# A change to a kernel

A Trainium2 kernel in raw Bass. Each change is traced through the code before it is run; then its result is given, and at the end why.

## The inputs

From the reference program:

~~~python
D_MODEL = 1024
BATCH = 1
SEQ = 256
DEPTH = 2
GRID_W = 64
CTX_LEN = 256
RMS_EPS = 1e-6
ROPE_BASE = 10000.0
FNET_GROUPS = 4
FNET_GROUP_DIM = 64
FNET_WIDTH = FNET_GROUPS * FNET_GROUP_DIM
NA_HEADS = 12
NA_HEAD_DIM = 64
NA_WIDTH = NA_HEADS * NA_HEAD_DIM
NA_KH = 8
NA_KW = 16
NA_KEYW = 2 * NA_KW
NA_NCB = GRID_W // NA_KW
AB_IN = FNET_WIDTH + 3 * NA_WIDTH
AB_OUT = FNET_WIDTH + NA_WIDTH
RET_HEADS = 4
RET_DK = D_MODEL // RET_HEADS
RET_DV = 2 * RET_DK
RET_QK = RET_HEADS * RET_DK
RET_V = RET_HEADS * RET_DV
RET_IN = 2 * RET_QK + 2 * RET_V
RET_CHUNK = 128
N_EXPERTS = 16
N_GROUPS = 4
EXPERTS_PER_GROUP = N_EXPERTS // N_GROUPS
TOP_K = 2
D_EXPERT = D_MODEL // 2
DEPTH_2 = 1
EPS = 1e-6
ATTN_GROUPS = ((128, 1), (512, 4), (2048, 16))
N_GROUPS_2 = 3
HEADS_PER_GROUP = 8
HEAD_DIM = 64
ATTN_WIDTH = HEADS_PER_GROUP * HEAD_DIM
N_ATTN_HEADS = N_GROUPS_2 * HEADS_PER_GROUP
ATTN_QKV_COLS = N_GROUPS_2 * 3 * ATTN_WIDTH
NUM_BUCKETS = 32
REL_MAX_DISTANCE = 1024
def setup_inputs(seed=0):
    out = dict(first_inputs(seed))
    for name, value in second_inputs(seed + 1).items():
        if name != "x":
            out[name + "_2"] = value
    return out
def setup_inputs(seed=0):
    import zlib
    import numpy as np
    out = dict(_drawn_inputs(seed))
    spreads = {}
    factors = {'na_rpb': 8.0,
     'norm_w_2': 3.946,
     'q_norm_w_2': 8.0,
     'k_norm_w_2': 8.0,
     'rel_bias_2': 3.478,
     'lb_fwd_2': 3.077,
     'lb_bwd_2': 3.207,
     'hg_norm_w_2': 8.0}
    for name, (base, spread) in spreads.items():
        noise = np.random.default_rng([zlib.crc32(name.encode()), seed]).standard_normal(out[name].shape)
        drawn = base * np.exp(spread * noise) if base else spread * noise
        out[name] = jnp.asarray(drawn.astype(out[name].dtype))
    for name, factor in factors.items():
        out[name] = (out[name] * factor).astype(out[name].dtype)
    return out
~~~

## The kernel

This version passes the check below. Parts that the changes do not touch are left out, as marked.

~~~python
from contextlib import ExitStack
import numpy as np
import concourse.bass as bass
from concourse import mybir
F32 = mybir.dt.float32
BF16 = mybir.dt.bfloat16
F32R = mybir.dt.float32r
I32 = mybir.dt.int32
U32 = mybir.dt.uint32
ALU = mybir.AluOpType
ACT = mybir.ActivationFunctionType
AX = mybir.AxisListType
P = 128
D = 1024
KT = D // P
SEQ = 256
T = 2 * SEQ
CTX, LAT = slice(0, SEQ), slice(SEQ, T)
# ... lines 19 to 30 left out
EXPERTS = 16
# ... lines 32 to 49 left out
B_MOE0 = B_ADA2 + 5
B_RET = B_MOE0 + 48
# ... lines 52 to 54 left out
B_IB = B_MOE1 + 48
B_Z1 = B_IB + 2
# ... lines 57 to 138 left out
def build(nc, w_all, h0, smalls, rpb, cst_d, ca_d, cb_d, cc_d, sel_d, toep_d, xtok_d, y_d, out_d):
    ctx = ExitStack()
    with ctx:
        def sb(name, cols):
            return ctx.enter_context(nc.sbuf_tensor(name, [P, cols], F32))
        def sem(name):
            return ctx.enter_context(nc.semaphore(name))
        ps = ctx.enter_context(nc.psum_tensor("ps", [P, 8, 512], F32))
        with nc.sbuf_tensor("ring", [P, SLOTS * BLK], F32) as ring:
            pass
        ring_r = ctx.enter_context(nc.sbuf_tensor("ring_r", [P, SLOTS * BLK], F32R))
        with nc.sbuf_tensor("hT", [P, KT * T], F32) as hT_:
# ... lines 151 to 153 left out
        with nc.sbuf_tensor("XT", [P, KT * T], F32) as XT_:
            pass
        XT = XT_[:, :].rearrange("p (k t) -> p k t", k=KT)
        XT_lo = ctx.enter_context(nc.sbuf_tensor("XT_lo", [P, KT * T], F32R))[:, :].rearrange("p (k t) -> p k t", k=KT)
# ... lines 158 to 162 left out
        inv_rms = sb("inv_rms", T)
        tiny = sb("tiny", 64)
        eps_col, eps2_col = tiny[:, 32:33], tiny[:, 34:35]
# ... lines 166 to 168 left out
        with nc.sbuf_tensor("arena", [P, 30400], F32) as arena:
            pass
        with nc.sbuf_tensor("arena_r", [P, 30400], F32R) as arena_r:
            pass
        with nc.sbuf_tensor("below_lo", [P, 6144], F32), nc.sbuf_tensor("last_lo", [P, 4096], F32R) as last_lo:
            pass
        with nc.sbuf_tensor("reto_xs", [P, 4096], F32R) as reto_xs, nc.sbuf_tensor("below_g", [P, 10240], F32), \
                nc.sbuf_tensor("reto_los", [P, 4096], F32R) as reto_los:
# ... lines 177 to 193 left out
        def as_f32(rounded):
            return rounded.bitcast(F32)
# ... lines 196 to 231 left out
        cg = area(1024, 8192).rearrange("p (w t c) -> p w t c", w=2, t=4)
        last_hot = area(29056, 512).rearrange("p (t s) -> p t s", t=4)
        last_sel = area_r(29568, 512)
        last_y = [area_r(at, 1024) for at in (13312, 12288)]
# ... lines 236 to 238 left out
        last_gate = rt2[:, 452:453]
# ... lines 240 to 290 left out
        tok_row = ctx.enter_context(nc.sbuf_tensor("tok_row", [P, 8], I32))
# ... lines 292 to 301 left out
        nm_sq, nm_ms, nm_std, nm_tmp, nm_x = map(sem, ("nm_sq", "nm_ms", "nm_std", "nm_tmp", "nm_x"))
# ... lines 303 to 315 left out
        xt_mm, xt_ev, x_st, sel_rdy, pos_mm, full_rdy, slots_rdy, ix_mm, ix_rdy = map(sem, (
            "xt_mm", "xt_ev", "x_st", "sel_rdy", "pos_mm", "full_rdy", "slots_rdy", "ix_mm", "ix_rdy"))
        f_x, f_xa, f_xd, f_u1, f_u3, f_s, f_h, f_ht, f_he, f_d, f_ya, f_hh, f_cmb, f_cT = map(sem, (
            "f_x", "f_xa", "f_xd", "f_u1", "f_u3", "f_s", "f_h", "f_ht", "f_he", "f_d", "f_ya", "f_hh", "f_cmb", "f_cT"))
# ... lines 320 to 322 left out
        xg_ld, y_st = ([[sem(f"{n}{i}{j}") for j in range(2)] for i in range(2)] for n in ("xg_ld", "y_st"))
        c_ld = [sem(f"c_ld{i}") for i in range(3)]
        low_ld = [sem(f"low_ld{i}") for i in range(2)]
        low_rdy, ly_hi, ly_lo = map(sem, ("low_rdy", "ly_hi", "ly_lo"))
# ... lines 327 to 347 left out
        def squares_of(i):
            if i == 1:
                return area(0, 4096).rearrange("p (k t) -> p k t", k=KT)
            return XT[:, :, CTX] if i == 4 else XT[:, :, slice(*NORM_COLS[i])]
        def tile_ld(layer):
            return ((c_ld[0], 0), (xg_ld[0][0], 112), (xg_ld[0][1], 128), (c_ld[2], 0)) if layer == 0 else \
                ((c_ld[1], 0), (xg_ld[1][0], 112))
# ... lines 355 to 358 left out
        def na_q(seg, q):
            return slice(seg * SEQ + q * P, seg * SEQ + (q + 1) * P)
        def half(h):
            return slice(HD * (h % 2), HD * (h % 2) + HD)
# ... lines 363 to 379 left out
        def mix_half(j):
            return j % 4, slice(4 * (j // 4), 4 * (j // 4) + 4)
# ... lines 382 to 403 left out
        g_hi, g_lo = hT_r[:, :, CTX], last_lo[:, 0:2048].rearrange("p (k t) -> p k t", k=KT)
        at_hi, at_lo = XT_lo[:, 0:4, CTX], XT_lo[:, 4:KT, CTX]
        zg_hi, zg_lo = hT_r[:, :, CTX], last_lo[:, 2048:4096].rearrange("p (k t) -> p k t", k=KT)
# ... lines 407 to 446 left out
        def z_piece(p):
            if p < 8:
                return B_IB + p // 4, p % 4, True, area_r((3072, 4096, 7168, 26304)[p] if p < 4 else 14336 + 1024 * (p % 4), 1024)
            if p < 56:
# ... lines 451 to 453 left out
                return B_Z1 + (p - 8) // 4, p % 4, False, area_r(at, 1024)
# ... lines 455 to 488 left out
        def _(sp):
            sp.dma_start(sm[:, :], smalls).then_inc(ld_sm, 16)
            sp.dma_start(hT[:, 0:4], h0[:, 0:4]).then_inc(ld_h, 16)
            sp.dma_start(hT[:, 4:KT], h0[:, 4:KT]).then_inc(ld_h2, 16)
# ... lines 493 to 499 stand in the diff
                    with sp.Fori(0, EXPERTS - 1) as e:
                        for j in range(3):
                            sp.wait_ge(w_free[(n + j) % SLOTS], e + freed_before(n + j))
                            sp.dma_start(slot(n + j), w_all[e * 3 + (n + j)]).then_inc(w_full[(n + j) % SLOTS], 16)
                    n += 3 * (EXPERTS - 1)
                    continue
                if n - SLOTS in mod_blocks:
                    sp.wait_ge(mr_mm, mod_blocks.index(n - SLOTS) + 1)
                else:
                    sp.wait_ge(w_free[n % SLOTS], freed_before(n))
                if n in holds:
                    sp.wait_ge(*holds[n])
                sp.dma_start(slot(n), w_all[n]).then_inc(w_full[n % SLOTS], 16)
                n += 1
            for a, b in ((0, 4), (4, 7), (7, KT)):
                sp.wait_ge(yo_ev, b)
                sp.dma_start(out_d[:, a:b], XT[:, a:b, LAT]).then_inc(out_done, 16)
            sp.wait_ge(out_done, 48)
        @block.gpsimd
        def _(pool):
            def gather(layer):
                nt = 4 if layer == 0 else 2
                pool.wait_ge(ix_rdy, 2 * layer + 1)
                pool.wait_ge(x_st, 64 if layer == 0 else 96)
                for e in range(1, EXPERTS):
                    if e == 2:
                        pool.wait_ge(ix_rdy, 2 * layer + 2)
                    if e >= 2:
# ... lines 528 to 538 stand in the diff
            def ungather(layer):
                pool.dma_start(sel[0:EXPERTS], sel_d).then_inc(ld_sel[layer], 16)
                pool.sem_inc(*((c_ld[2], 16) if layer == 0 else (xg_ld[1][0], 128)))
            pool.wait_ge(mod_ready, 2)
# ... lines 543 to 555 left out
            for i, (hp, q) in enumerate(AT_PAIRS):
                if i >= 4:
                    pool.wait_ge(sx_neg, AT0 + i - 3)
                for e in range(2):
                    pool.dma_start(bias2[i % 4][:, e].rearrange("p (g k) -> p g k", g=AT_G), bass.AP(
# ... lines 561 to 563 left out
        def _(pe):
# ... lines 565 to 599 left out
            def norm_sum(i, k, first=0, weight=ones, bank=7):
# ... lines 601 to 603 left out
                if k == KT - 1:
                    last.then_inc(nm_ms, 1)
# ... lines 606 to 679 left out
            def routed(layer):
# ... lines 681 to 684 left out
                base = B_MOE0 if layer == 0 else B_MOE1
# ... lines 686 to 696 left out
                def pick_rows():
# ... lines 698 to 703 left out
                    last.then_inc(f_x, 1)
# ... lines 705 to 710 left out
                def quarter(e, j, n, q, to, ks, cols, first, final, done=None):
                    quarter_wait(e, n, q)
                    for i, k in enumerate(ks):
                        for m, (x, w) in enumerate(((x_hi, w_hi), (x_lo, w_hi), (x_hi, w_lo))):
                            last = nc.tensor.matmul(to, x[:, j, k], w[:, q, i * cols:(i + 1) * cols],
                                                    start=(first and i == 0 and m == 0), stop=(final and i == len(ks) - 1 and m == 2))
                    last.then_inc(split_used if done is None else done, 1)
                def turn_rows(e, j, half_e):
                    pe.wait_ge(xg_ld[layer][j], half_e * 16 + 16 * j)
# ... lines 720 to 724 left out
                    last.then_inc(f_x, 1)
# ... lines 726 to 729 left out
                def turn(e, j, first, last_e, half_e):
# ... lines 731 to 760 left out
                    for k in range(4):
# ... lines 762 to 764 left out
                        for n in range(2):
                            cols = slice(n * 512, (n + 1) * 512)
# ... lines 767 to 788 left out
                for t in range(nt):
                    pe.wait_ge(f_cmb, 4 * layer + t + 1)
                    for m in range(4):
                        turn_tile(t, m)
                for m in range(KT):
# ... lines 794 to 797 left out
                    if m % 4 == 0:
                        pe.wait_ge(ly_lo, 2 * layer + m // 4 + 1)
# ... lines 800 to 1113 left out
            def gla_scores(h):
# ... lines 1115 to 1119 left out
                for d in range(2):
                    for c in range(NCH):
                        t = slice(c * CH, (c + 1) * CH)
# ... lines 1123 to 1131 left out
                for j in range(2):
                    for d in range(2):
                        pair = slice(64 * j, 64 * j + 64)
# ... lines 1135 to 1174 left out
            def spread_heads(v):
# ... lines 1176 to 1179 left out
                rows = slice(32 * (v % 4), 32 * (v % 4) + 32)
# ... lines 1181 to 1196 left out
            for b in range(10):
                for hf in range(2):
# ... lines 1199 to 1201 left out
                    if b < 7:
                        for m in range(2):
                            if 1 <= 2 * u + m <= 4:
                                gla_spread(2 * u + m - 1)
                            elif 2 * u + m == 5:
# ... lines 1207 to 1229 left out
            def last_tile(p, out, x_hi, x_lo, first_x=None, tile=slice(0, P)):
# ... lines 1231 to 1278 left out
            for m in range(8):
                if m >= 3:
                    pe.wait_ge(ya_ev, m - 2)
                last_tile(8 + m // 2, ps[:, 4 + m % 3, 0:SEQ], at_hi, at_lo, LO_AT if m == 0 else None,
                          slice(m % 2 * P, m % 2 * P + P)).then_inc(ya_mm, 1)
# ... lines 1284 to 1288 left out
        def _(act):
            def z_split(p):
                n, q, turned, buf = z_piece(p)
                if q == 0:
                    act.wait_ge(w_full[n % SLOTS], 16 * (n // SLOTS + 1))
                if z_free(p):
                    act.wait_ge(*z_free(p))
                nc.scalar.activation(z_hi(p), z_part(p, ring), ACT.Copy).then_inc(dw_hi, 1)
            def table(func):
                nc.scalar.activation(tiny[:, 36:37], eps_col, func)
# ... lines 1299 to 1301 left out
            def norm_root(i):
                a, b = NORM_COLS[i]
                act.wait_ge(nm_ms, i + 1)
                nc.scalar.activation(inv_rms[:, 0:b - a], ps[:, 7, 0:b - a], ACT.Sqrt, bias=eps2_col if i == 4 else eps_col,
# ... lines 1306 to 1314 stand in the diff
                part = XT[:, k, seg * SEQ:(seg + 1) * SEQ]
                for dst in (to[:, k], part)[:2 if both else 1]:
                    last = nc.scalar.activation(dst, part, ACT.Identity, scale=gains[:, i, k, seg:seg + 1],
                                                bias=modc[:, i // 2, 24 * (i % 2) + k, seg:seg + 1])
                last.then_inc(nm_x, 1)
            def norm_out(i):
                a, b = NORM_COLS[i]
                act.wait_ge(mod_ready, (2, 4, 4, 5)[i])
                for n, k in enumerate(ROUTER_K[i // 2]):
                    act.wait_ge(nm_tmp, NORM_AT[i] + n + 1)
                    for seg in range(1) if i == 1 and k % 2 else range(a // SEQ, 2):
                        part = XT[:, k, seg * SEQ:(seg + 1) * SEQ]
                        last = nc.scalar.activation(part, part, ACT.Identity, scale=gains[:, i, k, seg:seg + 1],
                                                    bias=modc[:, i // 2, 24 * (i % 2) + k, seg:seg + 1])
                    last.then_inc(nm_x, 1)
            def router(layer):
# ... lines 1331 to 1334 left out
                for tt in range(nt):
# ... lines 1336 to 1342 left out
                    act.dma_start(xtok_d[tt * P:(tt + 1) * P], xtok[:, tt]).then_inc(x_st, 16)
# ... lines 1344 to 1348 left out
            def ret_split(p):
                n = B_RET + p // 4
                if p % 4 == 0:
                    act.wait_ge(w_full[n % SLOTS], 16 * (n // SLOTS + 1))
                if ret_free(p):
                    act.wait_ge(*ret_free(p))
                nc.scalar.activation(ret_hi(p), part_of(n, p % 4, p // 4 in RET_V, ring), ACT.Copy).then_inc(dw_hi, 1)
            def routed(layer):
# ... lines 1357 to 1360 left out
                gmin = rt2[:, 344:344 + nt]
                base = B_MOE0 if layer == 0 else B_MOE1
                def copy_rows(e, j):
                    act.wait_ge(f_x, e + (c + 1))
                    nc.scalar.activation(x_hi[:, j], ps[:, 0:2, :].rearrange("p b (k s) -> p (b k) s", k=4), ACT.Copy).then_inc(f_xa, 1)
                def split(e, n, qs):
                    b = base + n
                    for q in qs:
# ... lines 1369 to 1372 left out
                        elif n == 2 and q % 2:
                            act.wait_ge(f_u3, e * 2 + (2 * c + 1 + q // 2))
                        elif q < 3:
                            act.wait_ge(split_used, e * 8 + (8 * c + (1, 4, 7)[n] + (q // 2 if n == 2 else q)))
                        elif layer or not isinstance(e, int) or e:
# ... lines 1378 to 1384 left out
                def last_hi():
                    act.wait_ge(ix_rdy, 2 * layer + 2)
                    for n in range(2):
                        nc.scalar.activation(last_y[0][:, n * 512:(n + 1) * 512], ps[:, 5 + n, :], ACT.Copy,
                                             scale=last_gate).then_inc(ly_hi, 1)
                    act.sem_inc(f_ya, 1)
                def lower_rows(ts):
                    act.wait_ge(low_ld[layer], 16 * nt)
                    for t in ts:
                        nc.scalar.activation(cg[:, 1, t], cg[:, 1, t], ACT.Copy, scale=gmin[:, t:t + 1]).then_inc(low_rdy, 1)
                def turn(e, j, first, last_e, half_e):
# ... lines 1396 to 1399 left out
                    if first and j == 0:
                        act.wait_ge(x_st, 64 if layer == 0 else 96)
                    hidden_hi(e, 0)
                    split(e, 2, (3,))
                    hidden_hi(e, 1)
# ... lines 1405 to 1413 stand in the diff
                    if last_e:
                        last_hi()
                        return
                    nc.scalar.activation(ey[:, j], ps[:, 5:7, :].rearrange("p b c -> p (b c)"), ACT.Copy).then_inc(f_ya, 1)
                    act.wait_ge(f_ya, e + (c + 1))
                    act.dma_start(y_d[bass.ds(e * P, P)], ey[:, j]).then_inc(y_st[layer][j], 16)
                split(0, 0, range(4))
                copy_rows(0, 0)
                for j in range(2):
                    turn(j, j, True, False, 0)
                with act.Fori(1, EXPERTS // 2 - 1) as i:
                    for j in range(2):
# ... lines 1426 to 1441 stand in the diff
                              (ly_hi, 2), (low_rdy, 4 if layer == 0 else 2)):
                    act.sem_inc(s_, n)
                nt = 4 if layer == 0 else 2
                act.wait_ge(gb_mm, GB * layer + 1)
# ... lines 1446 to 1450 left out
                if layer == 0:
                    for p in range(4):
                        ret_split(p)
                act.wait_ge(res_done, 2 * layer + 2)
                if layer == 1:
                    for p in range(4):
                        z_split(p)
# ... lines 1458 to 1486 left out
            def bias_rows(r, kr):
                act.dma_start(bias_na[(r % 2) * GRID_W:(r % 2 + 1) * GRID_W, r // 2, :, (ROWS - 1 - kr) * GRID_W:(ROWS - kr) * GRID_W],
                              bass.AP(tensor=rpb.tensor,
                                      offset=(kr - r + NA_KH - 1) * RPB_W + NA_KW - GRID_W,
                                      ap=[[1, GRID_W], [RPB_HEAD, NA_H], [1, GRID_W]])).then_inc(ld_rpb, 16)
            table(ACT.Sqrt)
# ... lines 1493 to 1500 left out
            for k in range(KT):
                act.wait_ge(mod_ready, 1 + k // 4)
                act.wait_ge(nm_tmp, k + 1)
                for seg in range(2):
                    toks = slice(seg * SEQ, (seg + 1) * SEQ)
                    last = nc.scalar.activation(mix_x[:, k, toks], XT[:, k, toks], ACT.Identity, scale=gains[:, 0, k, seg:seg + 1],
                                                bias=modc[:, 0, k, seg:seg + 1])
# ... lines 1508 to 1517 left out
            for u in range(22):
# ... lines 1519 to 1521 left out
                elif u < 14:
                    dst = qkT[:, u - 2, :]
                elif u < 18:
# ... lines 1525 to 1527 left out
                nc.scalar.activation(dst, ps[:, u % 4, 0:(256 if 14 <= u < 18 else 512)], ACT.Copy,
                                     scale=-0.125 if 2 <= u < 8 else 1.0).then_inc(mx_ev, 1)
                if u < 14:
                    mix_split(u + 5)
                elif u == 17:
# ... lines 1533 to 1555 left out
            for i in range(len(NA_PAIRS) + 2):
# ... lines 1557 to 1564 left out
                if i < len(NA_PAIRS):
# ... lines 1566 to 1569 left out
                    for e in range(2):
                        last = nc.scalar.activation(probs0[:, i % 2, e, 0:nk], ps[:, 2 * (i % 2) + e, 0:nk], ACT.Exp, scale=-1.0,
                                                    bias=stat[:, 8 * i + e:8 * i + e + 1],
                                                    accum_out=stat[:, 8 * i + 2 + e:8 * i + 3 + e])
                    last.then_inc(sx_e, 1)
                if i in MOD_ROWS_AT:
                    a = 8 + MOD_ROWS_AT.index(i)
# ... lines 1577 to 1586 left out
            table(ACT.Sqrt)
# ... lines 1588 to 1598 left out
            for p in range(4, 8):
                ret_split(p)
            nc.scalar.activation(dec_t[:, 0:8], sm[:, SM["decay"]], ACT.Exp).then_inc(lg_ready, 1)
            def decays(h):
# ... lines 1603 to 1606 left out
                nc.scalar.activation(decayT[:, h % 2, 0:2].rearrange("p k t -> p (k t)"), cb[:, CB["ctx_f"]], ACT.Exp,
                                     scale=dec_t[:, 48 + h:49 + h])
                nc.scalar.activation(rope_t[:, h % 2, 0:2].rearrange("p k t -> p (k t)"), cb[:, CB["ctx_b"]], ACT.Exp,
                                     scale=dec_t[:, 52 + h:53 + h]).then_inc(dk_exp, 1)
            for u in range(48):
# ... lines 1612 to 1617 left out
                elif b < 4:
                    dst, n = kR.rearrange("p h ab t -> p (h ab) t")[:, u - 8], T
                elif b < 8:
# ... lines 1621 to 1624 left out
                if 4 <= u < 44:
                    ret_split(u + 4)
# ... lines 1627 to 1641 left out
            for h in range(RET_H):
# ... lines 1643 to 1655 left out
                nc.scalar.activation(irR, ps[:, 4, 0:SEQ], ACT.Sqrt, bias=eps_col, scale=1.0 / 512).then_inc(rn_std, 1)
# ... lines 1657 to 1669 left out
            table(ACT.Sqrt)
            for m in range(KT):
                act.wait_ge(*((rp_ev, 48 + m + 1) if m < KT - 1 else (res_done, 3)))
                norm_square(3, m)
                if m < 6:
                    reto_split(10 + m)
            norm_root(3)
# ... lines 1677 to 1685 stand in the diff
            nc.scalar.activation(lbt[:, 48:80], lbt[:, 16:48], ACT.Exp).then_inc(lb_e, 1)
            funcs = (ACT.Sigmoid, ACT.Sigmoid, ACT.Copy, ACT.Silu, ACT.Sigmoid, ACT.Sigmoid)
            for u in range(4):
                act.wait_ge(ib_mm, u + 1)
                nc.scalar.activation(ib[:, u % 2, (u // 2) * 512:(u // 2 + 1) * 512], ps[:, u, :], ACT.Copy).then_inc(ib_ev, 1)
            for u in range(24):
# ... lines 1692 to 1694 left out
                for p in (12 + 2 * u, 13 + 2 * u):
                    if p < 56:
                        z_split(p)
# ... lines 1698 to 1700 left out
                if u in (12, 13):
                    act.wait_ge(b_rdy, u - 11)
                    nc.scalar.activation(lf[:, u - 12], bc[:, u - 12], ACT.Exp)
                    nc.scalar.activation(bc[:, u - 12], bc[:, u - 12], ACT.Exp, scale=-1.0).then_inc(e_rdy, 1)
            z_split(56)
            for h in range(HG):
# ... lines 1707 to 1710 left out
                if h >= HG - 2:
                    z_split(57 + h - (HG - 2))
            act.wait_ge(hn_mm, HG)
            nc.scalar.activation(r8, ps[0:HG, 6, 0:SEQ], ACT.Sqrt, bias=eps_col[0:HG], scale=1.0 / P).then_inc(hn_std, 1)
            for p in range(59, 61):
                z_split(p)
            def at_exp(i):
                act.wait_ge(sx_neg, AT0 + i + 1)
                for e in range(2):
                    p2 = probs2[i % 3][e]
                    last = nc.scalar.activation(p2, p2, ACT.Exp, scale=-1.0, bias=stat2[:, 8 * i + e:8 * i + e + 1],
                                                accum_out=stat2[:, 8 * i + 2 + e:8 * i + 3 + e])
                last.then_inc(sx_e, 1)
            for u in range(20):
# ... lines 1725 to 1730 left out
                elif u < 14:
# ... lines 1732 to 1737 left out
                for p in (range(61 + 2 * u, 63 + 2 * u) if u < 14 else range(0)):
                    z_split(p)
# ... lines 1740 to 1742 left out
                if u in (14, 16):
                    for p in range(89 + 4 * ((u - 14) // 2), 93 + 4 * ((u - 14) // 2)):
                        if p < 96:
                            z_split(p)
                if u == 13:
                    act.wait_ge(qn_mm, 6)
                    nc.scalar.activation(rr2, ps[:, 6, 0:SEQ], ACT.Sqrt, bias=eps_col, scale=1.0 / HD).then_inc(qn_std, 1)
# ... lines 1750 to 1786 left out
        def _(dve):
            steps = [0]
            def link(ins):
                steps[0] += 1
                ins.then_inc(dve_step, 1)
                dve.wait_ge(dve_step, steps[0])
            def mods_out(a, bank, at=0):
# ... lines 1794 to 1799 left out
                if a in (1, 3):
                    dve.wait_ge(mt_ev, a + 1)
                    half_k = slice(m - 8, m - 4)
# ... lines 1803 to 1806 left out
                elif c % 6 == 3:
# ... lines 1808 to 1813 left out
            def norm(i):
                a, b = NORM_COLS[i]
                r = inv_rms[:, 0:b - a]
                dve.wait_ge(nm_std, i + 1)
                if i in (2, 4):
                    r = inv_rms[:, (LAT, CTX)[i // 4]]
# ... lines 1820 to 1822 left out
                for n, k in enumerate(ROUTER_K[i // 2] if i else range(KT)):
                    last = nc.vector.tensor_tensor(XT[:, k, a:b], hT[:, k, a:b], r, ALU.mult)
                    if i == 1 and k % 2:
                        link(last)
                        last = nc.vector.tensor_scalar(XT[:, k, LAT], XT[:, k, LAT], gains[:, 1, k, 1:2], modc[:, 0, 24 + k, 1:2],
# ... lines 1828 to 1833 left out
            def z_split(*ps_):
                for p in ps_:
                    dve.wait_ge(dw_hi, DW_Z + p + 1)
                    nc.vector.tensor_tensor(z_part(p, ring_r), z_part(p, ring), as_f32(z_hi(p)), ALU.subtract).then_inc(dw_lo, 1)
# ... lines 1838 to 1847 left out
            def ret_split(p):
                n = B_RET + p // 4
                dve.wait_ge(dw_hi, DW_RET + p + 1)
                nc.vector.tensor_tensor(part_of(n, p % 4, p // 4 in RET_V, ring_r), part_of(n, p % 4, p // 4 in RET_V, ring),
                                        as_f32(ret_hi(p)), ALU.subtract).then_inc(dw_lo, 1)
# ... lines 1853 to 1895 left out
            def routed(layer):
# ... lines 1897 to 1906 left out
                rmax, rsum, gmax, gmin = (rt2[:, 320 + 8 * j:320 + 8 * j + nt] for j in range(4))
                before_last, kept = (rt2[:, 456 + 8 * j:456 + 8 * j + nt] for j in range(2))
# ... lines 1909 to 1914 left out
                def tokens(part, a, b):
                    dve.wait_ge(ix_mm, 2 * layer + part)
                    if part == 2:
                        nc.vector.tensor_copy(last_sel[:, 0:nt * P], ps[:, 2, 0:nt * P])
                        nc.vector.tensor_copy(last_gate, ps[:, 7, 201:202])
# ... lines 1920 to 1930 left out
                last.then_inc(slots_rdy, 1)
                link(nc.vector.tensor_tensor(te(tmp), te(ps[:, 5, 0:n16]), cst[:, CST["row1"]].unsqueeze(1).broadcast_to([P, nt, 16]), ALU.add))
                def weights_of_rows():
                    link(nc.vector.tensor_tensor(val, tmp, chosen, ALU.mult))
# ... lines 1935 to 1950 stand in the diff
                    dve.wait_ge(f_xa, e + (c + 1))
                    nc.vector.tensor_tensor(x_lo[:, j], ps[:, 0:2, :].rearrange("p b (k s) -> p (b k) s", k=4),
                                            as_f32(x_hi[:, j]), ALU.subtract).then_inc(f_xd, 1)
                def split(e, n, qs):
                    for q in qs:
                        dve.wait_ge(hi_rdy, e * 12 + (q0 + 4 * n + q + 1))
                        nc.vector.tensor_tensor(w_lo[:, q], slot(base + n, "p (q c) -> p q c", q=4)[:, q], as_f32(w_hi[:, q]),
                                                ALU.subtract).then_inc(*split_signal(base + n, q))
                def gate_half(e, j, c2):
                    cols = slice(c2 * 256, c2 * 256 + 256)
# ... lines 1961 to 1963 left out
                    nc.vector.tensor_tensor(eh[:, j, cols], es[:, j, cols], ps[:, (1, 3)[c2], 0:256], ALU.mult).then_inc(f_h, 1)
                def hidden_lo(e, c2):
                    dve.wait_ge(f_hh, e * 2 + (2 * c + 1 + c2))
                    nc.vector.tensor_tensor(ehT_lo[:, 2 * c2:2 * c2 + 2],
                                            ps[:, 4, c2 * 256:c2 * 256 + 256].rearrange("p (k s) -> p k s", k=2),
                                            as_f32(ehT_hi[:, 2 * c2:2 * c2 + 2]), ALU.subtract).then_inc(f_he, 1)
                def turn(e, j, first, last_e, half_e):
# ... lines 1971 to 1983 left out
                    if begin:
                        tokens(2, 2, EXPERTS)
                    hidden_lo(e, 1)
                    split(e, 2, (3,))
# ... lines 1988 to 1995 stand in the diff
                tokens(1, 1, 2)
                split(0, 0, (1, 2, 3))
                for t in range(nt - 2):
                    hot(t, 2, EXPERTS)
# ... lines 2000 to 2003 left out
                with dve.Fori(1, EXPERTS // 2 - 1) as i:
                    for j in range(2):
                        turn(i * 2 + j, j, False, False, i)
                for j in range(2):
# ... lines 2008 to 2024 stand in the diff
                    for seg in range(t0 // SEQ, 2):
                        part = hT[:, m, seg * SEQ:(seg + 1) * SEQ]
# ... lines 2027 to 2034 stand in the diff
                              (ix_rdy, 2), (slots_rdy, 3), (lo_rdy, 144), (ly_lo, 2)):
                    dve.sem_inc(s_, n)
                after, steps[0] = steps.pop(), steps.pop()
# ... lines 2038 to 2040 left out
                if layer == 1:
                    z_split(*range(4))
                else:
                    for p in range(4):
                        ret_split(p)
                dve.sem_inc(dve_step, after - steps[0])
                steps[0] = after
            def experts(layer):
# ... lines 2049 to 2051 left out
                dve.wait_ge(x_st, 64 if layer == 0 else 96)
# ... lines 2053 to 2056 left out
                with dve.Fori(0, EXPERTS) as e:
                    for m in range(4):
                        dve.wait_ge(up3, e * 4 + (u0 + m + 1))
                        nc.vector.tensor_tensor(gated[:, m % 2, 0:n], ps[:, 2 * (m % 2) + 1, 0:n],
                                                Gt[:, bass.ds(e, 1), 0:n].rearrange("p e t -> p (e t)"), ALU.mult).then_inc(gated_rdy, 1)
# ... lines 2062 to 2083 left out
            nc.vector.memset(eps_col, EPS).then_inc(tick_ready, 1)
# ... lines 2085 to 2089 left out
            dve.wait_ge(nm_std, 1)
            link(nc.vector.reciprocal(inv_rms[:, 0:T], inv_rms[:, 0:T]))
            dve.wait_ge(ld_h, 16)
            dve.wait_ge(ld_h2, 16)
            def scaled(k):
                nc.vector.tensor_tensor(XT[:, k], hT[:, k], inv_rms[:, 0:T], ALU.mult).then_inc(nm_tmp, 1)
# ... lines 2096 to 2100 left out
            def mix_early(j):
                p, k = mix_half(j)
                dve.wait_ge(dw_hi, j + 1)
                nc.vector.tensor_tensor(mix_lo(p)[:, k], mix_part(p, ring)[:, k], as_f32(mix_hi(p)[:, k]),
                                        ALU.subtract).then_inc(dw_lo, 1)
            def mix_split(p):
                dve.wait_ge(dw_hi, DW_MIX + p + 1)
                nc.vector.tensor_tensor(mix_lo(p), mix_part(p, ring), as_f32(mix_hi(p)), ALU.subtract).then_inc(dw_lo, 1)
            for k in range(KT):
# ... lines 2110 to 2123 left out
                nc.vector.tensor_tensor(XT_lo[:, k], XT[:, k], as_f32(mix_x[:, k]), ALU.subtract).then_inc(nm_lo, 1)
# ... lines 2125 to 2146 left out
            def mixo_split(p):
                n = B_MIXO + p // 4
                dve.wait_ge(dw_hi, DW_MO + p + 1)
                nc.vector.tensor_tensor(part_of(n, p % 4, False, ring_r), part_of(n, p % 4, False, ring), as_f32(mo_w[p % 5]),
                                        ALU.subtract).then_inc(dw_lo, 1)
            def mixo_x(k):
                dve.wait_ge(xo_hi, k + 1)
                nc.vector.tensor_tensor(XT_lo[:, k], XT[:, k], as_f32(mo_x[:, k]), ALU.subtract).then_inc(nm_lo, 1)
            for i in range(len(NA_PAIRS) + 3):
                if i < len(NA_PAIRS):
# ... lines 2157 to 2160 left out
                    if seg:
                        link(last)
                        for e in range(2):
                            s = ps[:, 2 * (i % 2) + e, LAT]
# ... lines 2165 to 2182 left out
                if i in MOD_OUT_AT:
                    a = 8 + MOD_OUT_AT.index(i)
# ... lines 2185 to 2203 left out
            def norm_lo(i, k, seg, n, hi, scaled=False):
# ... lines 2205 to 2209 left out
                nc.vector.tensor_tensor(XT_lo[:, k, seg * SEQ:(seg + 1) * SEQ], part, as_f32(hi[:, k]), ALU.subtract).then_inc(nm_lo, 1)
            norm(2)
            for k in range(KT + 1):
                if k < KT:
                    nc.vector.tensor_tensor(XT[:, k, LAT], hT[:, k, LAT], inv_rms[:, LAT], ALU.mult).then_inc(nm_tmp, 1)
                if k:
                    norm_lo(2, k - 1, 1, k - 1, ret_x[1], scaled=True)
            for p in range(4, 6):
                ret_split(p)
            link(nc.vector.reciprocal(inv_rms[:, CTX], inv_rms[:, CTX]))
            for k in range(KT):
                nc.vector.tensor_tensor(XT[:, k, CTX], hT[:, k, CTX], inv_rms[:, CTX], ALU.mult).then_inc(nm_tmp, 1)
            for p in range(6, 8):
                ret_split(p)
            dve.wait_ge(lg_ready, 1)
            nc.vector.tensor_scalar(dec_t[:, 8:16], dec_t[:, 0:8], -1.0, 1.0, ALU.mult, ALU.add).then_inc(lg_ready, 1)
            for u in range(KT):
                norm_lo(2, u, 0, KT + u, ret_x[0], scaled=True)
                if u % 2:
                    ret_split(8 + u // 2)
# ... lines 2230 to 2274 left out
            def reto_split(p):
                dve.wait_ge(dw_hi, DW_RETO + p + 1)
                nc.vector.tensor_tensor(reto_part(p, ring_r), reto_part(p, ring), as_f32(reto_hi(p)), ALU.subtract).then_inc(dw_lo, 1)
            def reto_rows(h):
                dve.wait_ge(xo_hi, KT + h + 1)
                nc.vector.tensor_tensor(reto_lo[:, 4 * h:4 * h + 4], gR[:, 4 * h:4 * h + 4], as_f32(reto_x[:, 4 * h:4 * h + 4]),
                                        ALU.subtract).then_inc(nm_lo, 1)
# ... lines 2282 to 2320 left out
            for k in range(KT + 1):
# ... lines 2322 to 2324 left out
                if k:
                    dve.wait_ge(nm_x, NORM_AT[4] + k)
                    nc.vector.tensor_tensor(XT_lo[:, k - 1, LAT], XT[:, k - 1, LAT], as_f32(z_x[:, k - 1]),
                                            ALU.subtract).then_inc(nm_lo, 1)
            z_split(*range(4, 12))
            dve.wait_ge(nm_std, 6)
# ... lines 2331 to 2400 left out
            nc.vector.tensor_tensor(v16(32), a[:, 1], v16(0), ALU.subtract).then_inc(lb_s, 1)
# ... lines 2402 to 2455 left out
            for p in range(61, 89):
                z_split(p)
                if 69 < p < 86 and p % 2 == 0:
                    k = (p - 70) // 2
                    dve.wait_ge(xo_hi, KT + RET_H + k + 1)
                    nc.vector.tensor_tensor(g_lo[:, k], g_b[:, k], as_f32(g_hi[:, k]), ALU.subtract).then_inc(nm_lo, 1)
# ... lines 2462 to 2470 left out
            def last_split(p):
                dve.wait_ge(dw_hi, DW_LAST + p + 1)
                nc.vector.tensor_tensor(last_part(p, ring_r), last_part(p, ring), as_f32(last_hi(p)), ALU.subtract).then_inc(dw_lo, 1)
            def attended_lo(hp):
                dve.wait_ge(xo_hi, 2 * KT + RET_H + hp + 1)
                nc.vector.tensor_tensor(at_lo[:, hp], z2[:, hp], as_f32(at_hi[:, hp]), ALU.subtract).then_inc(nm_lo, 1)
# ... lines 2477 to 2519 left out
            def summed_lo(m):
                dve.wait_ge(xo_hi, 2 * KT + RET_H + 4 + m + 1)
                nc.vector.tensor_tensor(zg_lo[:, m], zgA[:, m], as_f32(zg_hi[:, m]), ALU.subtract).then_inc(nm_lo, 1)
# ... lines 2523 to 2533 left out
            for m in range(8):
                dve.wait_ge(yo_mm, m + 1)
                nc.vector.tensor_tensor(XT[:, m, LAT], hT[:, m, LAT], ps[:, m % 4, 0:SEQ], ALU.add).then_inc(yo_ev, 1)
# ... lines 2537 to 2542 left out
def kernel(**inputs):
# ... lines 2544 to 2588 left out
    args = {k: nc.dram_tensor(k, v.shape, F32, kind="ExternalInput").ap() for k, v in arrays.items()}
    args["toep_d"] = nc.dram_tensor("toep_d", (24, 512), F32, kind="Internal").ap()
    args["xtok_d"] = nc.dram_tensor("xtok_d", (T, D), F32, kind="Internal").ap()
    args["y_d"] = nc.dram_tensor("y_d", ((EXPERTS - 1) * P, D), F32, kind="Internal").ap()
    args["out_d"] = nc.dram_tensor("out_d", (P, KT, SEQ), F32, kind="ExternalOutput").ap()
# ... lines 2594 to 2596 left out
~~~

## The check

Each version is built for the chip and then run in the instruction-level simulator with its race detector on. The run must end, and the outputs must be finite and agree with the reference within bounds. A version can fail by a data race, a semaphore race, a deadlock, NaN or inf, wrong values, a read of memory that it has not written, or a refusal by the build. The simulator fills memory that was never written with NaN and refuses most reads of bytes that still belong to an earlier tile.

## Change 1, to the kernel above

~~~diff
--- before.py
+++ after.py
@@ -493,7 +493,7 @@
             sp.dma_start(cst[:, :], cst_d).then_inc(ld_cst, 16)
             for j in range(SLOTS):
                 sp.dma_start(slot(j), w_all[j]).then_inc(w_full[j], 16)
-            holds = {B_MOE0 + 1: (x_st, 64), B_RET: (c_ld[2], 16), B_IB + 1: (xg_ld[1][0], 128), B_Z1: (f_cmb, 6)}
+            holds = {B_MOE0 + 1: (x_st, 64), B_RET: (c_ld[2], 16), B_IB: (xg_ld[1][0], 128), B_Z1: (f_cmb, 6)}
             n = SLOTS
             while n < N_BLK:
                 if n in (B_MOE0 + 3, B_MOE1 + 3):
@@ -528,11 +528,13 @@
                         pool.wait_ge(f_x, EXPERTS * layer + e - 1)
                     pool.indirect_dma_start(xg[:, e % 2], None, xtok_d, bass.IndirectOffsetOnAxis(
                         ap=slot_tok[:, e:e + 1].bitcast(U32), axis=0)).then_inc(xg_ld[layer][e % 2], 16)
+                pool.wait_ge(f_x, EXPERTS * (layer + 1))
                 pool.wait_ge(y_st[layer][1], 112)
+                pool.wait_ge(y_st[layer][0], 112)
+                for t in range(nt):
+                    pool.indirect_dma_start(cg[:, 1, t], None, y_d[0:(EXPERTS - 2) * P], bass.IndirectOffsetOnAxis(
+                        ap=tok_row[:, 4 + t:5 + t].bitcast(U32), axis=0)).then_inc(low_ld[layer], 16)
                 pool.wait_ge(y_st[layer][0], 128)
-                for t in range(nt):
-                    pool.indirect_dma_start(cg[:, 1, t], None, y_d, bass.IndirectOffsetOnAxis(
-                        ap=tok_row[:, 4 + t:5 + t].bitcast(U32), axis=0)).then_inc(low_ld[layer], 16)
                 for t, (landed, _) in enumerate(tile_ld(layer)):
                     pool.indirect_dma_start(cg[:, 0, t], None, y_d, bass.IndirectOffsetOnAxis(
                         ap=tok_row[:, t:t + 1].bitcast(U32), axis=0)).then_inc(landed, 16)
@@ -1306,9 +1308,6 @@
                                      scale=1.0 / D).then_inc(nm_std, 1)
             def norm_roots(layer):
                 norm_root(2 * layer + 2)
-                if layer == 1:
-                    act.wait_ge(nm_ms, 6)
-                    nc.scalar.activation(inv_rms[:, LAT], ps[:, 6, 0:SEQ], ACT.Sqrt, bias=eps_col, scale=1.0 / D).then_inc(nm_std, 1)
             def norm_hi(i, k, seg, n, to, both=False):
                 act.wait_ge(mod_ready, (2, 4, 4, 5)[i])
                 act.wait_ge(nm_tmp, NORM_AT[i] + n + 1)
@@ -1405,9 +1404,8 @@
                     if not last_e:
                         copy_rows(e + 1, 1 - j)
                         split(e + 1, 0, range(4))
-                    elif layer == 1:
-                        for p in range(4):
-                            z_split(p)
+                    else:
+                        lower_rows(range(nt))
                     act.wait_ge(f_d, e * 2 + (2 * c + 2))
                     if not first:
                         act.wait_ge(y_st[layer][j], half_e * 16)
@@ -1426,16 +1424,17 @@
                         turn(i * 2 + j, j, False, False, i)
                 for j in range(2):
                     turn(EXPERTS - 2 + j, j, False, j == 1, EXPERTS // 2 - 1)
-                if layer == 0:
-                    lower_rows(range(4))
-                else:
-                    lower_rows(range(2))
+                if layer == 1:
+                    for p in range(2):
+                        z_split(p)
                 table(ACT.Sqrt)
                 for m in range(KT):
                     act.wait_ge(*((f_cT, (KT - 1) * layer + m + 1) if m < KT - 1 else (res_done, 2 * layer + 2)))
                     norm_square(2 * layer + 2, m)
-                    if layer == 0 and m < 4:
-                        ret_split(m)
+                    if layer == 0 and m in (2, 3, 4, 5):
+                        ret_split(m - 2)
+                    if layer == 1 and m in (1, 3):
+                        z_split(2 + m // 2)
                 norm_roots(layer)
             def dense(layer):
                 for s_, n in ((f_xa, 16), (f_s, 16), (f_ya, 16), (f_hh, 32), (hi_rdy, 192), (y_st[layer][1], 128),
@@ -1677,9 +1676,11 @@
             norm_out(3)
             router(1)
             by_load(act, 1, routed, dense)
+            act.wait_ge(nm_ms, 6)
             for k in range(KT):
                 act.wait_ge(nm_tmp, NORM_AT[4] + k + 1)
                 nc.scalar.activation(z_x[:, k], XT[:, k, LAT], ACT.Copy).then_inc(nm_x, 1)
+            nc.scalar.activation(inv_rms[:, LAT], ps[:, 6, 0:SEQ], ACT.Sqrt, bias=eps_col, scale=1.0 / D).then_inc(nm_std, 1)
             for p in range(4, 12):
                 z_split(p)
             act.wait_ge(lb_s, 1)
@@ -1935,16 +1936,22 @@
                     nc.vector.tensor_reduce(rsum, te(val), AX.X, ALU.add)
                     link(nc.vector.tensor_reduce(rmax, te(val), AX.X, ALU.max))
                     link(nc.vector.tensor_scalar(before_last, rmax, P * (EXPERTS - 1) + 0.5, None, ALU.is_lt))
-                    link(nc.vector.tensor_tensor(kept, rmax, before_last, ALU.mult))
-                    nc.vector.tensor_scalar(tok_row[:, 0:nt], kept, 1.0, -1.0, ALU.max, ALU.add)
                     link(nc.vector.tensor_tensor(te(top), te(val), rmax.unsqueeze(2).broadcast_to([P, nt, 16]), ALU.is_equal))
                     link(nc.vector.tensor_tensor(rsum, rsum, rmax, ALU.subtract))
-                    nc.vector.tensor_scalar(tok_row[:, 4:4 + nt], rsum, -1.0, None, ALU.add)
+                    link(nc.vector.tensor_tensor(kept, rsum, before_last, ALU.mult))
+                    nc.vector.tensor_scalar(tok_row[:, 4:4 + nt], kept, 1.0, -1.0, ALU.max, ALU.add)
+                    link(nc.vector.tensor_tensor(rmax, rmax, rsum, ALU.subtract))
+                    link(nc.vector.tensor_tensor(rmax, rmax, before_last, ALU.mult))
+                    link(nc.vector.tensor_tensor(rmax, rmax, rsum, ALU.add))
+                    nc.vector.tensor_scalar(tok_row[:, 0:nt], rmax, -1.0, None, ALU.add)
                     link(nc.vector.tensor_tensor(tmp, top, gates, ALU.mult))
                     link(nc.vector.tensor_tensor(tmp2, gates, tmp, ALU.subtract))
                     nc.vector.tensor_reduce(gmin, te(tmp2), AX.X, ALU.add)
                     link(nc.vector.tensor_reduce(gmax, te(tmp), AX.X, ALU.add))
+                    link(nc.vector.tensor_tensor(gmax, gmax, gmin, ALU.subtract))
                     link(nc.vector.tensor_tensor(gmax, gmax, before_last, ALU.mult))
+                    link(nc.vector.tensor_tensor(gmax, gmax, gmin, ALU.add))
+                    link(nc.vector.tensor_tensor(gmin, gmin, before_last, ALU.mult))
                 q0 = 12 * c
                 base = B_MOE0 if layer == 0 else B_MOE1
                 def copy_rows(e, j):
@@ -1988,8 +1995,6 @@
                     if not last_e:
                         copy_rows(e + 1, 1 - j)
                         split(e + 1, 0, range(4))
-                    elif layer == 1:
-                        z_split(*range(4))
                     if begin:
                         weights_of_rows()
                 split(0, 0, (0,))
@@ -2008,17 +2013,23 @@
                     turn(EXPERTS - 2 + j, j, False, j == 1, EXPERTS // 2 - 1)
                 if layer == 0:
                     mods_out(15, 7, 64)
-                dve.wait_ge(y_st[layer][0], 128)
-                for n in range(2):
-                    dve.wait_ge(ly_hi, 2 * layer + n + 1)
-                    cols = slice(n * 512, (n + 1) * 512)
-                    nc.vector.scalar_tensor_tensor(last_y[1][:, cols], ps[:, 5 + n, :], last_gate, as_f32(last_y[0][:, cols]),
-                                                   ALU.mult, ALU.subtract).then_inc(ly_lo, 1)
+                def last_lo():
+                    dve.wait_ge(y_st[layer][0], 128)
+                    for n in range(2):
+                        dve.wait_ge(ly_hi, 2 * layer + n + 1)
+                        cols = slice(n * 512, (n + 1) * 512)
+                        nc.vector.scalar_tensor_tensor(last_y[1][:, cols], ps[:, 5 + n, :], last_gate, as_f32(last_y[0][:, cols]),
+                                                       ALU.mult, ALU.subtract).then_inc(ly_lo, 1)
                 for t, (landed, before) in enumerate(tile_ld(layer)):
+                    if t == 3:
+                        last_lo()
                     dve.wait_ge(landed, before + 16)
                     dve.wait_ge(low_rdy, 4 * layer + t + 1)
                     nc.vector.scalar_tensor_tensor(cg[:, 0, t], cg[:, 0, t], gmax[:, t:t + 1], cg[:, 1, t], ALU.mult,
                                                    ALU.add).then_inc(f_cmb, 1)
+                if layer == 1:
+                    last_lo()
+                    z_split(0)
                 t0 = 0 if layer == 0 else SEQ
                 for m in range(KT):
                     dve.wait_ge(f_c, KT * layer + m + 1)
@@ -2027,8 +2038,10 @@
                         last = nc.vector.scalar_tensor_tensor(part, ps[:, m % 4, seg * SEQ - t0:(seg + 1) * SEQ - t0],
                                                               modc[:, layer, 40 + m, seg:seg + 1], part, ALU.mult, ALU.add)
                     last.then_inc(f_cT if m < KT - 1 else res_done, 1)
-                    if layer == 0 and m in (2, 4, 6, 7):
-                        ret_split((2, 4, 6, 7).index(m))
+                    if layer == 0 and m in (3, 5, 6, 7):
+                        ret_split((3, 5, 6, 7).index(m))
+                    if layer == 1 and m in (1, 3, 5):
+                        z_split(1 + m // 2)
                 steps.append(steps[0])
             def dense(layer):
                 for s_, n in ((f_xd, 16), (f_h, 32), (f_he, 32), (f_cT, KT - 1), (f_cmb, 4 if layer == 0 else 2),
~~~

### Trace

**1. Hunks in order.**
- SP `holds`: the key for `(xg_ld[1][0], 128)` moves from `B_IB + 1` to `B_IB`.
- Pool: waits on `f_x` and on `y_st[layer][0]` at 112 are added. The low gathers into `cg[:, 1, t]` read `y_d[0:(EXPERTS - 2) * P]` ahead of the 128 wait.
- Act `norm_roots`: the LAT root (bank 6, `inv_rms[:, LAT]`, `nm_std`) leaves.
- Act `turn`: `lower_rows(range(nt))` stands in the last turn, and `z_split` leaves it.
- Act tail: `z_split` 0 and 1, then 2 and 3 at m = 1 and 3. `ret_split` 0..3 runs at m = 2..5.
- Act after `by_load`: wait `nm_ms` 6, the `z_x` copies, then the LAT root.
- DVE `weights_of_rows`: new row and gate algebra on `rmax`, `rsum`, `kept`, `gmax`, `gmin`.
- DVE `turn`: `z_split` leaves.
- DVE tail: `last_lo` comes later. `z_split` 0, then 1..3 at m = 1, 3, 5. `ret_split` runs at m = 3, 5, 6, 7.

**2. Row algebra.** `val` carries slot + 1, so `rmax` belongs to the higher expert and `rsum - rmax` to the lower one. `before_last` is 1 when `rmax` is at most 1920, that is, the higher expert is at most 14.
- Before = 1: `kept` = low and `tok_row[4..]` = low - 1. `rmax` becomes (high - low) + low, so `tok_row[0..]` = high - 1. The gates are gmax and gmin.
- Before = 0: `kept` = 0, max with 1, minus 1, gives row 0. `rmax` becomes low, so `tok_row[0..]` = low - 1, with gate (gmax - gmin) * 0 + gmin = gmin. The second gate is 0.

The expert-15 share is carried by `last_gate` and `last_y`. The sums agree, and the integers are far below 2^24.

**3. Can a low index pass row 1791?** A live low index needs high at most 14, hence low at most 13, hence row at most 14 * 128 - 1 = 1791. The slice holds exactly 1792 rows. Low expert 14 occurs only with high expert 15, and that row goes through the `cg[:, 0]` gather.

**4. Hazards inside the algebra.** `top` reads the original `rmax` under `link` before `rmax` is rewritten. `kept` is linked before its `tensor_scalar`. Each `rmax` step is linked. `gmin` is reduced without a link, but `link` on the following `gmax` reduce waits for a later instruction of an engine that the Trainium skill calls strict FIFO, so `gmax - gmin` does not read it stale. The last two writes are linked. The link count is kept in Python, and the dense branch adds `after - steps[0]`, so the larger count balances.

**5. Are the low rows stored when read?** Stores with j = 0 are e = 0, 2, .., 14; the e = 12 store brings `y_st[layer][0]` to 112. Stores with j = 1 are e = 1, .., 13, which give 112. Could e = 14's store supply part of the 112? Before writing `ey` for e = 14, act waits `y_st[layer][0]` at 7 * 16 = 112, so that store is issued only after 112 is full. It writes rows 1792..1919, outside the slice. The high gathers still follow the wait on 128.

**6. Is the destination of the low gathers free?** `cg[:, 1, t]` covers arena columns 5120..9215 for four tiles, and 5120..7167 in layer 1. The old wait implied that expert 14 was finished; the new one implies only `f_x` = 16 * (layer + 1), the turning of expert 15's rows out of `xg`, plus stores 12 and 13. That `f_x` value is met by one `pick_rows` and fifteen `turn_rows`. Buffers expert 15 uses could not lie there before either, since the old gathers also ran during its turn. `ey` seems to share 12288..14335 with `last_y`, clear of `cg`. Expert 14's own halves (`x_hi[:, 0]`, `x_lo[:, 0]`, `es`, `eh`) have layouts among the left-out lines. This remains the one open place.

**7. Does `lower_rows` in the last turn deadlock?** Act blocks on `low_ld[layer]` = 16 * nt. Pool needs `f_x` complete, which act's own `copy_rows(15)` already required in turn 14, and stores 12 and 13, already issued. By then act has done both `hidden_hi` calls and `split(e, 2, (3,))` for expert 15, so the tensor engine is not starved. `gmin` was written in the first turn and is reached through many later DVE signals. `low_rdy` totals 4 and 2, as the dense branch adds.

**8. The hold on `B_IB`.** `xg_ld[1][0]` gets 7 * 16 = 112 from even experts and 128 from the t = 1 high gather. That gather needs e = 14's store, which needs no `B_IB` data. Act's `z_split(0)` now comes after turn 15, with `last_hi` already issued, so no cycle forms. All of B_MOE1 is loaded ahead of it.

**9. The z hi buffers.** Pieces 0..2 go to 3072, 4096, 7168, each 1024 wide. Layer 1's `cg` occupies 1024..3071 and 5120..7167, so none touches it. Piece 3 is at 26304. All are written later than before. `z_free` is left out, but its conditions were met earlier than this in the old order.

**10. Interleaving at the tail.** Layer 0: DVE at m = 3 wants ret 0, which act issues at m = 2 after `f_cT` 3. DVE at 5 wants ret 1 (act m = 3), at 6 ret 2 (act m = 4, `f_cT` 5), at 7 ret 3 (act m = 5, `f_cT` 6). All earlier values are already posted. Layer 1: DVE `z_split(0)` waits on act work that precedes any `f_cT` wait. DVE m = 1 wants z 1, also early; m = 3 wants z 2 (act m = 1); m = 5 wants z 3 (act m = 3). The totals are four each, as in dense.

**11. Delayed `last_lo`.** It reads banks 5 and 6, and `f_cmb` now releases `turn_tile` first. Could the tensor engine write banks 5 or 6 meanwhile? The body of `turn_tile` is left out, but it runs for m < 4, and the results are read as `ps[:, m % 4, ...]`, so banks 0..3 are indicated. The last-expert matmuls wait `ly_lo`. Within `last_lo`, bank 5 + n is read only after act's `ly_hi` for that bank. The layer 1 sum in bank 6 depends on squares after `f_cT`, later in DVE order. `last_lo` keeps its wait on `y_st[layer][0]` 128 before writing 12288.

**12. The moved LAT root.** `norm(4)` needs `nm_std` 5 and uses `inv_rms[:, CTX]`. The sixth increment now follows the `z_x` copies, and DVE asks for 6 only after `z_split` 4..11, whose hi parts act issues after the root. The `nm_ms` 6 wait stays ahead of `z_x`. Could bank 6 be overwritten before the root reads it? The `ib` units use banks 0..3, and later units need pieces from act instructions behind the root. The order holds.

**13. Weighing.** No printed line yields a fault. The riskiest new access is the early gather into `cg[:, 1, t]` while expert 14 finishes. It is closed for `xg` by `pool.wait_ge(f_x, EXPERTS * (layer + 1))` and for DRAM by the row slice with the two 112 waits; the unseen expert-14 layouts leave a data race as the main alternative, then a bank clash in `turn_tile`. The forecast is a pass.

Verdict before the run: it passes the check (chance of passing: 77 in 100).

### Result

The version passed the check. It also gave the right result on a Trainium2 chip.

## Why change 1 passed

A near version failed with a data race:

~~~text
RaceCondition: Single-core race (core 0)
WRITE(XT_lo) without proper synchronization with prior op READ(XT) which is PE instruction #7380, but this WRITE is only synchronized with PE instructions through #7379.
Prior Instruction I-7015 :  PE Matmult wait:S[nm_sq]>=33 out=[dt.float32@ps_set+3072:[[4096, 128], [1, 256]]] in=[dt.float32@XT_set:[[4096, 128], [1, 256]], dt.float32@cst_set+128:[[952, 128], [1, 128]]] start_tensor_calc=True stop_tensor_calc=False tile_size=(128, 128) tile_position=(0, 0) 
[cut]
~~~

From that version to this one:

~~~diff
--- before.py
+++ after.py
@@ -533,5 +533,5 @@
                 pool.wait_ge(y_st[layer][0], 112)
                 for t in range(nt):
-                    pool.indirect_dma_start(cg[:, 1, t], None, y_d, bass.IndirectOffsetOnAxis(
+                    pool.indirect_dma_start(cg[:, 1, t], None, y_d[0:(EXPERTS - 2) * P], bass.IndirectOffsetOnAxis(
                         ap=tok_row[:, 4 + t:5 + t].bitcast(U32), axis=0)).then_inc(low_ld[layer], 16)
                 pool.wait_ge(y_st[layer][0], 128)
@@ -1677,8 +1677,8 @@
             router(1)
             by_load(act, 1, routed, dense)
+            act.wait_ge(nm_ms, 6)
             for k in range(KT):
                 act.wait_ge(nm_tmp, NORM_AT[4] + k + 1)
                 nc.scalar.activation(z_x[:, k], XT[:, k, LAT], ACT.Copy).then_inc(nm_x, 1)
-            act.wait_ge(nm_ms, 6)
             nc.scalar.activation(inv_rms[:, LAT], ps[:, 6, 0:SEQ], ACT.Sqrt, bias=eps_col, scale=1.0 / D).then_inc(nm_std, 1)
             for p in range(4, 12):
~~~

The most fragile place is the reuse of the XT bytes after the second sum of squares. In the near version `act.wait_ge(nm_ms, 6)` stood after the `z_x` copies, so the copies and their `nm_x` increments could run before the bank-6 sum had read its squares. Its message fits: the PE read of XT has `wait:S[nm_sq]>=33` and output at `ps_set+3072`, which is 6 * 512, bank 6. The write to `XT_lo`, declared after the temporary `XT` is released and so likely over the same bytes, was ordered only through PE #7379, one short of #7380.

The message does not name the writer. The read covers 256 columns from offset 0, the CTX part named by `squares_of(4)`. The printed DVE write `XT_lo[:, k - 1, LAT]` covers other columns, so the writer is likely the Act copy into `z_x`, whose layout is left out.

Here the wait precedes the loop, so every copy, and every DVE write released by `nm_x`, follows the sixth sum. The kernel before the change had the wait inside `norm_roots`, ahead of the copies.

The rule, from the message and the code: a write over bytes that PE reads needs a wait that covers the last of those reads.

The trace in hindsight. Step 12 holds the deciding order, "The `nm_ms` 6 wait stays ahead of `z_x`", but it asks only whether bank 6 is overwritten before the root. It does not ask whether the squares in XT are overwritten before PE reads them. Step 13 ranks the early gather as the main risk, not this reuse.



Steps 6, 9 and 11 rested on left-out lines: expert 14's layouts, `z_free` and the body of `turn_tile`. The pass settles these doubts for the simulator, and the chip run gave the right result. What the full `y_d` operand would have done alone is not run.

To carry over. When a semaphore wait moves together with the instruction that reads a sum, check also which later writes that wait was holding back from the sum's source operand, especially where two names share bytes.
